# A change to a kernel

A Trainium2 kernel in raw Bass. Each change is traced through the code before it is run; then its result is given, and at the end why.

## The inputs

From the reference program:

~~~python
D_MODEL = 1024
BATCH = 1
SEQ = 1024
DEPTH = 1
CHUNK = 64
Q_BLOCK = 128
HEAD_DIM = 64
SB_HEADS = 8
SW_HEADS = 8
SW_KV_HEADS = 2
SW_GROUP = SW_HEADS // SW_KV_HEADS
SB_WIDTH = SB_HEADS * HEAD_DIM
SW_WIDTH = SW_HEADS * HEAD_DIM
SW_KV_WIDTH = SW_KV_HEADS * HEAD_DIM
MIX_WIDTH = SB_WIDTH + SW_WIDTH
IN_WIDTH = 3 * SB_WIDTH + SW_WIDTH + 2 * SW_KV_WIDTH
IN_SPLITS = [SB_WIDTH, 2 * SB_WIDTH, 3 * SB_WIDTH, 3 * SB_WIDTH + SW_WIDTH,
             3 * SB_WIDTH + SW_WIDTH + SW_KV_WIDTH]
WINDOW = 128
WINDOW_CHUNKS = WINDOW // CHUNK
KV_SPAN = 2 * Q_BLOCK
N_BUCKETS = 32
MAX_DISTANCE = 128
N_EXPERTS = 32
TOP_K = 4
D_FF = 1024
SWIGLU_LIMIT = 7.0
SWIGLU_ALPHA = 1.702
MOE_BLOCK = 128
RMS_EPS = 1e-5
kernel_name = "hybrid_stickbreak_swa_sinks_moe_block"
_drawn_inputs = setup_inputs
def setup_inputs(seed: int = 0) -> dict:
    key = jax.random.key(seed)
    ks = jax.random.split(key, 20)
    f32 = jnp.float32
    n = lambda k, shape, s: (jax.random.normal(k, shape, f32) * s)
    return {
        "x": n(ks[0], (BATCH, SEQ, D_MODEL), 1.0),
        "attn_norm": 1.0 + n(ks[1], (DEPTH, D_MODEL), 0.05),
        "w_in": n(ks[2], (DEPTH, D_MODEL, IN_WIDTH), D_MODEL ** -0.5),
        "b_in": n(ks[3], (DEPTH, IN_WIDTH), 0.02),
        "sb_out_norm": 1.0 + n(ks[4], (DEPTH, SB_WIDTH), 0.05),
        "sw_out_norm": 1.0 + n(ks[5], (DEPTH, SW_WIDTH), 0.05),
        "sinks": n(ks[6], (DEPTH, SW_HEADS), 0.5),
        "rel_bias_table": n(ks[7], (N_BUCKETS, SW_HEADS), 0.5),
        "w_out": n(ks[8], (DEPTH, MIX_WIDTH, D_MODEL), MIX_WIDTH ** -0.5),
        "b_out": n(ks[9], (DEPTH, D_MODEL), 0.02),
        "ffn_norm": 1.0 + n(ks[10], (DEPTH, D_MODEL), 0.05),
        "w_router": n(ks[11], (DEPTH, D_MODEL, N_EXPERTS), D_MODEL ** -0.5),
        "b_router": n(ks[12], (DEPTH, N_EXPERTS), 0.01),
        "w_gate_up": n(ks[13], (DEPTH, N_EXPERTS, D_MODEL, 2 * D_FF), D_MODEL ** -0.5),
        "b_gate_up": n(ks[14], (DEPTH, N_EXPERTS, 2 * D_FF), 0.02),
        "w_down": n(ks[15], (DEPTH, N_EXPERTS, D_FF, D_MODEL), D_FF ** -0.5),
        "b_down": n(ks[16], (DEPTH, N_EXPERTS, D_MODEL), 0.02),
        "final_norm": 1.0 + n(ks[17], (D_MODEL,), 0.05),
    }
def setup_inputs(seed=0):
    import zlib
    import numpy as np
    out = dict(_drawn_inputs(seed))
    spreads = {}
    factors = {'sinks': 6.489, 'b_gate_up': 6.841, 'b_down': 7.836}
    for name, (base, spread) in spreads.items():
        noise = np.random.default_rng([zlib.crc32(name.encode()), seed]).standard_normal(out[name].shape)
        drawn = base * np.exp(spread * noise) if base else spread * noise
        out[name] = __import__('jax').numpy.asarray(drawn.astype(out[name].dtype))
    for name, factor in factors.items():
        out[name] = (out[name] * factor).astype(out[name].dtype)
    return out
~~~

## The kernel

This version passes the check below. Parts that the changes do not touch are left out, as marked.

~~~python
from contextlib import ExitStack
import numpy as np
import concourse.bass as bass
from concourse import mybir
ALU = mybir.AluOpType
ACT = mybir.ActivationFunctionType
AX = mybir.AxisListType
F32 = mybir.dt.float32
F32R = mybir.dt.float32r
BF16 = mybir.dt.bfloat16
I32 = mybir.dt.int32
U32 = mybir.dt.uint32
P = 128
D = 1024
S = 1024
KT = D // P
NT = S // P
HD = 64
NH = 8
FF = 1024
# ... lines 21 to 23 left out
EXTRA = 64
# ... lines 25 to 30 left out
SPAN = 2 * P
# ... lines 32 to 34 left out
QK_CHUNKS, V_CHUNKS = 13, 5
CHUNKS = QK_CHUNKS + V_CHUNKS
W_SLOTS = 4
PAIRS = NH // 2
ORDER = (0, 4, 13, 1, 5, 14, 12, 2, 6, 15, 17, 3, 7, 16, 8, 9, 10, 11)
PAIR_CHUNKS = (3, 6, 10, 14)
FIRST, AHEAD = 3, (4, 4, 4, 3)
V_ORDER = (13, 14, 15, 17, 16)
# ... lines 43 to 48 stand in the diff
C_PAD_ROW = C_TOK_LO + NT
C_HALF = C_PAD_ROW + 2
C_ITEM_NO = C_HALF + 1
C_CODE = C_ITEM_NO + N_OVER
# ... lines 53 to 57 left out
def program(nc, x, attn_norm, w_in, b_in, sb_out_norm, sw_out_norm, sinks, rel_bias_table, w_out, b_out,
# ... lines 59 to 67 left out
    with ExitStack() as ctx:
# ... lines 69 to 83 left out
        ident_b = keep("ident_b", [P, P], BF16)
        causal_b = keep("causal_b", [P, P], BF16)
# ... lines 86 to 94 left out
        sinks_bc = keep("sinks_bc", [P, NH], F32)
        neg_max = keep("neg_max", [P, 2, NH], F32)
        row_sum = keep("row_sum", [P, 2, NH], F32)
# ... lines 98 to 107 left out
        def kb(name, shape, dtype, k):
            return at(name, shape, dtype, k * KB)
# ... lines 110 to 114 left out
        qk_pair = kb("qk_pair", [P, 2, 2, S], F32, 114)
        qk_sw = kb("qk_sw", [P, 5, S], F32, 130)
        v_pair = kb("v_pair", [P, 2, NT, P], F32, 150)
        v_sw = kb("v_sw", [P, NT, P], F32, 158)
        v_t = kb("v_t", [P, 2, 512], F32, 162)
        tA = kb("tA", [P, 2, S], F32, 166)
        tB = kb("tB", [P, 2, S], F32, 174)
        wT = kb("wT", [P, 2, NT, P], F32, 182)
        o_sb = kb("o_sb", [P, NT, 512], F32, 190)
        mix_bc = kb("mix_bc", [P, 2, 512], F32, 110)
        xn = kb("xn", [P, 2, D], F32, 166)
        onehot = kb("onehot", [NE, REL], F32, 174)
        rel_tab = kb("rel_tab", [NE, NH], F32, 176)
        rel_row = kb("rel_row", [NH, REL], F32, 177)
        inb_rows = kb("inb_rows", [CHUNKS, P], F32, 179)
        xt = kb("xt", [P, 3, D], F32, 190)
# ... lines 131 to 138 stand in the diff
        wo_high = kb("wo_high", [P, KT, D], F32R, 18)
        wo_low = kb("wo_low", [P, KT, D], F32R, 50)
        wo_sb = kb("wo_sb", [P, KT, D], F32, 82)
        h2 = kb("h2", [P, D], F32, 82)
        h2T = kb("h2T", [P, KT, P], F32, 86)
# ... lines 144 to 175 left out
        GT = at("GT", [NE, S], F32, Y + 4 * KB)
# ... lines 177 to 189 left out
        bank = ctx.enter_context(nc.psum_tensor("bank", [P, 8, 512], F32))
        ident = cst[:, C_ID:C_ID + P]
        def col(k):
            return st[:, k:k + 1]
# ... lines 194 to 225 left out
        v_done, o_kept = sem("v_done"), sem("o_kept")
        proj_ready, proj_done = sem("proj_ready"), sem("proj_done")
        bias_ready = sem("bias_ready")
        z_ready, ln_done, sum_done = sem("z_ready"), sem("ln_done"), sem("sum_done")
        logw_ready, w_ready = sem("logw_ready"), sem("w_ready")
        wt_psum, wt_done, o_done = sem("wt_psum"), sem("wt_done"), sem("o_done")
# ... lines 232 to 234 left out
        wo_high_ready, wo_split = sem("wo_high_ready"), sem("wo_split")
        mix_high_ready, mix_split = sem("mix_high_ready"), sem("mix_split")
        op_ready, xb_ready, x2_ready, x2_ssq, x2_var, x2_rstd = (
            sem("op_ready"), sem("xb_ready"), sem("x2_ready"), sem("x2_ssq"), sem("x2_var"), sem("x2_rstd"))
# ... lines 239 to 255 left out
        y_ready = sem("y_ready")
        act_passed, dve_passed, pe_passed, sp_passed, pool_passed = (
            sem("act_passed"), sem("dve_passed"), sem("pe_passed"), sem("sp_passed"), sem("pool_passed"))
        fb_ready, fin_sum, fin_ssq, fin_var, fin_rstd, fin_ready = (
# ... lines 260 to 272 stand in the diff
            wide = blocks(u) > 4
            if wide and nxt % 2:
                nxt += 1
            b = nxt % 4
# ... lines 277 to 283 left out
        def z(u):
            n = blocks(u)
            if units[u][2] == "sw":
                return bank[:, u % 2, 0:n * P]
            if n > 4:
                return bank[:, z_bank[u]:z_bank[u] + 2, :].rearrange("p a b -> p (a b)")[:, 0:n * P]
            return bank[:, z_bank[u], 0:n * P]
        HALF_STEPS = 3 * KT
        fill_end, halves_at, at_step = [], {}, 2 * FIRST * HALF_STEPS
        for p in range(PAIRS):
            begin = at_step
            for j in range(16):
                part = range(12) if j < 12 else range(12, 16)
# ... lines 297 to 311 left out
        def add_groups(key, n):
            first_group[key] = len(groups)
            for b in range(0, n, 4):
                groups.append((key, b, min(4, n - b)))
        for n in range(2 * FIRST):
            if v_half(n) is not None:
                add_groups(("v", v_half(n)), 4)
# ... lines 319 to 330 stand in the diff
            return not isinstance(key, int) and key[0] == "mix"
        def groups_through(key):
            n = blocks(key) if isinstance(key, int) else 4
            return first_group[key] + (n + 3) // 4
        def emptied_through(key):
            return sum(not is_mix(g[0]) for g in groups[:groups_through(key)])
        block = ctx.enter_context(nc.Block())
        @block.sync
        def _(sp):
            def load_chunk(at):
# ... lines 341 to 343 left out
                if 8 <= c < 12:
                    for half in range(2):
                        c0 = 1536 + HD * (c - 8 + 4 * half)
                        sp.dma_start(w_st[:, slot, :, HD * half:HD * half + HD],
                                     w_in[:, c0:c0 + HD].rearrange("(k p) f -> p k f", p=P)).then_inc(d_w[slot], 16)
                    return
                c0 = {12: 2048, 17: 2176}.get(c, 128 * c if c < 8 else 1024 + 128 * (c - 13))
                sp.dma_start(w_st[:, slot], w_in[:, c0:c0 + P].rearrange("(k p) f -> p k f", p=P)
                             ).then_inc(d_w[slot], 16)
            for t in range(3):
                sp.dma_start(xt[:, t], x[t * P:(t + 1) * P, :]).then_inc(d_x[t], 16)
                if t == 0:
                    sp.dma_start(cst[:], constants).then_inc(d_const, 16)
                    sp.dma_start(attn_bc[:], attn_norm.to_broadcast([P, D])).then_inc(d_attn, 16)
            small = [
# ... lines 359 to 368 left out
                lambda: sp.dma_start(sinks_bc[:], sinks.to_broadcast([P, NH])).then_inc(d_vb, 16),
# ... lines 370 to 454 left out
            sp.dma_start(final_bc[:], final_norm.rearrange("(a d) -> a d", a=1).to_broadcast([P, D])).then_inc(d_tail, 16)
# ... lines 456 to 463 left out
        def _(pool):
            pool.wait_ge(d_const, 16)
            def rstd(ready, n, done, dst, src):
                pool.wait_ge(ready, n)
                pool.tensor_tensor(dst, src, cst[:, C_HALF:C_HALF + 1], ALU.pow).then_inc(done, 1)
            for t in range(NT):
                rstd(var_done, t + 1, rstd_done, col(16 + t), col(8 + t))
            pool.wait_ge(d_swb, 16)
            pool.wait_ge(rstd_done, NT)
            pool.memset(swbias[0:64, :, 192:256], NEG).then_inc(bias_ready, 1)
            pool.wait_ge(bias_ready, 1)
# ... lines 475 to 488 stand in the diff
            for k in range(2):
                pool.dma_start(acc_dram[S + k * P:S + (k + 1) * P, :], y_sb[:]).then_inc(d_scatter, 16)
            def own(step, ins):
                ins.then_inc(pool_step, 1)
                pool.wait_ge(pool_step, step)
# ... lines 494 to 511 left out
            def add_rows(src, k, parts):
                pool.indirect_dma_start(acc_dram.rearrange("r (q d) -> (r q) d", q=parts), bass.IndirectOffsetOnAxis(
                    ap=scat_idx[:, k:k + 1].bitcast(U32), axis=0), src[:, 0:D // parts], None,
                    compute_op=ALU.add).then_inc(d_scatter, 16)
# ... lines 516 to 566 left out
        def _(pe):
            pe.wait_ge(d_const, 16)
            for t in range(NT):
                pe.wait_ge(xn_done, t + 1)
                for g in range(2):
# ... lines 572 to 577 left out
                    mm.then_inc(xnT_ready, 1)
            pe.wait_ge(d_rel, 32)
            pe.matmul(bank[0:NH, 7, 0:REL], rel_tab[:], onehot[:], start=True, stop=True).then_inc(setup_pe, 1)
# ... lines 581 to 584 left out
            def project_steps(begin, end):
                for step in range(begin, end):
                    c, half, r = step // (2 * HALF_STEPS), step // HALF_STEPS % 2, step % HALF_STEPS
                    n, k = 2 * c + half, r // 3
                    if r == 0:
# ... lines 590 to 594 left out
                        if n >= 1 + early:
                            pe.wait_ge(proj_done, n - early)
                    w_h, w_l = in_high[:, c % 2, k, :], in_low[:, c % 2, k, :]
                    cols = slice(512 * half, 512 * half + 512)
                    a, b = ((w_h, hT_high), (w_l, hT_high), (w_h, hT_low))[r % 3]
                    mm = pe.matmul(bank[:, proj_bank(n), :], a, b[:, k, cols], start=(r == 0), stop=(r == HALF_STEPS - 1))
                    if r == HALF_STEPS - 1:
                        mm.then_inc(proj_ready, 1)
            def wait_group(g):
                if g >= 2:
                    key = groups[g - 2][0]
                    n = sum(is_mix(x[0]) == is_mix(key) for x in groups[:g - 1])
                    if is_mix(key):
                        pe.wait_ge(mix_split, n)
                    else:
                        pe.wait_ge(wt_done, n)
            def turn(key):
# ... lines 612 to 618 stand in the diff
                else:
                    pe.wait_ge(mix_ready, 2 * key[1] + key[2] + 1)
                    src = o_row[:, key[1] % 2, key[2], :]
                for b in range(n):
                    g = first_group[key] + b // 4
                    if b % 4 == 0:
                        wait_group(g)
                    mm = pe.transpose(bank[:, 4 + g % 2, P * (b % 4):P * (b % 4) + P], src[:, P * b:P * b + P], ident)
                    if b % 4 == 3 or b == n - 1:
# ... lines 628 to 676 stand in the diff
                    pe.wait_ge(mix_split, 2 * t + 2)
                    if t == 0:
                        pe.wait_ge(wo_split, KT)
                        pe.wait_ge(logw_ready, SB)
                    else:
                        pe.wait_ge(x2_ready, t)
                for step in steps:
                    k, half = step // 2, step % 2
                    cols = slice(512 * half, 512 * half + 512)
                    m_h, m_l = mix_high[:, t % 2, k, :], mix_low[:, t % 2, k, :]
                    for a, b, first, last in ((m_h, wo_high, k == 0, False), (m_h, wo_low, False, False),
                                              (m_l, wo_high, False, k == KT - 1)):
                        mm = pe.matmul(bank[:, 2 + half, :], a, b[:, k, cols], start=first, stop=last)
                if steps[-1] == 2 * KT - 1:
                    mm.then_inc(op_ready, 1)
            def turn_h2(t, g):
                if g == 0:
                    pe.wait_ge(h2_ready, t + 1)
                if t == 0 and g == 0:
                    pe.wait_ge(d_vb, 48)
                if t >= 1 and g == 0:
                    pe.wait_ge(pos_ready, t)
                if t >= 1 or g >= 1:
                    pe.wait_ge(h2T_ready, 2 * t + g)
                for b in range(4):
                    k = 4 * g + b
                    mm = pe.transpose(bank[:, 7, P * b:P * b + P], h2[:, P * k:P * k + P], ident)
                mm.then_inc(h2T_psum, 1)
            def router(t):
                pe.wait_ge(h2T_ready, 2 * t + 2)
                for k in range(KT):
                    mm = pe.matmul(bank[:, 7, 0:3 * NE], h2T[:, k, :], wrt[:, k:k + 3, :].rearrange("p k e -> p (k e)"),
                                   start=(k == 0), stop=(k == KT - 1))
                mm.then_inc(lg_ready, 1)
            def ranks(t):
                pe.wait_ge(gates_ready, t + 1)
                for s in range(t):
# ... lines 714 to 733 stand in the diff
                    turn(("v", v_half(n)))
            ahead, filled = 0, 2 * FIRST * HALF_STEPS
            for u in range(NU):
                reach = 1 if u >= SB else 3
                while ahead < NU and ahead <= u + (2 if ahead < SB and blocks(ahead) > 4 else 1 if ahead > SB else reach):
                    scores(ahead)
                    ahead += 1
                for m in v_halves_at(u - 1):
                    turn(("v", m))
# ... lines 743 to 757 stand in the diff
            def slots(n, e):
                pe.wait_ge(sel_ready, n + 1)
                for k in range(2):
                    for t in range(NT):
                        mm = pe.matmul(bank[:, 6, 8 * k:8 * k + 6], sel[:, t, P * k:P * k + P],
                                       route[:, t, bass.ds(e, 1), :].rearrange("p a b -> p (a b)"),
                                       start=(t == 0), stop=(t == NT - 1))
                mm.then_inc(slots_psum, 1)
            def turn_rows(n):
                pe.wait_ge(d_gather, 16 * n + 16)
                for b in range(2):
                    for kk in range(4):
                        k = 4 * b + kk
                        mm = pe.transpose(bank[:, 1 + 2 * b, P * kk:P * kk + P], xg[:, 0, P * k:P * k + P], ident)
                    mm.then_inc(xT_psum, 1)
            def turn_extra_rows(n, n_tok):
                with pe.If(n_tok > P):
                    pe.wait_ge(d_gather_over, 16 * n + 16)
                    pe.sem_inc(pe_passed, 1)
                    for k in range(KT):
                        mm = pe.transpose(bank[:, 0, EXTRA * k:EXTRA * k + EXTRA], xg[0:EXTRA, 1, P * k:P * k + P],
                                          cst[0:EXTRA, C_ID:C_ID + EXTRA])
                    mm.then_inc(xo_psum, 1)
# ... lines 781 to 783 left out
            def expert_bias(i, h):
# ... lines 785 to 788 left out
                for g in range(2):
                    c0 = FF * g + HALF * h
                    pe.matmul(bank[:, 2 * h + g, :], pick[:], bias_hl[:, c0:c0 + HALF], start=True, stop=False)
            def hidden(i, h, ks):
                for k in ks:
# ... lines 794 to 800 left out
                    mm.then_inc(unit_used, 1)
# ... lines 802 to 919 left out
        def _(act):
            steps = [0]
            def chain(ins):
                steps[0] += 1
                ins.then_inc(act_step, 1)
                act.wait_ge(act_step, steps[0])
# ... lines 926 to 960 left out
            def empty(key):
                n = blocks(key) if isinstance(key, int) else 4
                for b in range(0, n, 4):
                    g = first_group[key] + b // 4
                    w = min(4, n - b)
                    act.wait_ge(wt_psum, g + 1)
                    src = bank[:, 4 + g % 2, 0:w * P].rearrange("p (k t) -> p k t", k=w)
                    if not isinstance(key, int):
                        m = key[1]
                        p, half = V_ORDER[m // 2] - QK_CHUNKS, m % 2
                        if p >= 2 and p < PAIRS:
                            act.wait_ge(o_done, 16 * (p - 1))
                        dst = v_sw[:, 4 * half:4 * half + 4, :] if p == PAIRS else v_pair[:, p % 2, 4 * half:4 * half + 4, :]
                    else:
                        if b == 0 and key >= 2:
                            act.wait_ge(o_done, key - 1)
                        dst = wT[:, key % 2, b:b + w, :] if key < SB else tD[:, key % 2, 0:w, :]
                    act.copy(dst, src).then_inc(wt_done, 1)
                    if not isinstance(key, int):
                        act.sem_inc(v_done, 1)
# ... lines 981 to 998 left out
            def softplus_tail(u):
                a = tA[:, u % 2, 0:blocks(u) * P]
                act.wait_ge(z_ready, u + 1)
# ... lines 1002 to 1004 left out
                chain(act.activation(a, a, ACT.Exp, scale=-1.0))
                act.activation(a, a, ACT.Ln, bias=1.0).then_inc(ln_done, 1)
            def weights(u):
                i, h, kind = units[u]
                act.wait_ge(logw_ready, u + 1)
                if kind == "sb":
# ... lines 1011 to 1019 stand in the diff
                if part:
                    act.wait_ge(o_row_done, i + 1)
                    src = o_row[:, i % 2, 1]
                else:
                    act.wait_ge(o_kept, SB // 2 - NT + i + 1)
                    if i == 0:
                        act.wait_ge(wo_split, KT)
                    src = o_sb[:, i]
                chain(act.activation(junk[:, 0:512], src, ACT.Square, accum_out=col(24 + n)))
                act.sem_inc(mix_ssq, 1)
            def sink_term(i):
                act.wait_ge(es_in, i + 1)
                act.activation(sw_den[:, 1], sw_den[:, 0], ACT.Exp).then_inc(es_done, 1)
# ... lines 1033 to 1043 left out
            def x2_square(t):
                act.wait_ge(x2_ready, t + 1)
                chain(act.activation(junk[:], x2[:, t % 2], ACT.Square, accum_out=col(t)))
                act.sem_inc(x2_ssq, 1)
            def h2_turned(t, g):
                act.wait_ge(h2T_psum, 2 * t + g + 1)
                if g == 0 and t >= 1:
                    act.wait_ge(lg_ready, t)
                act.copy(h2T[:, 4 * g:4 * g + 4, :], bank[:, 7, :].rearrange("p (k t) -> p k t", k=4)
                         ).then_inc(h2T_ready, 1)
            def soft_gates(t):
                act.wait_ge(ex_in, t + 1)
                act.activation(exl[:], lg[:], ACT.Exp, bias=col(80)).then_inc(ex_done, 1)
            def mix_high_part(t, part):
                g = first_group[("mix", t, part)]
                act.wait_ge(wt_psum, g + 1)
                if t >= 2:
# ... lines 1061 to 1094 stand in the diff
                    act.copy(x_high[:, 4 * b:4 * b + 4, :], bank[:, 1 + 2 * b, :].rearrange("p (k t) -> p k t", k=4)
                             ).then_inc(x_high_ready, 1)
            def extra_rows(n, n_tok):
                with act.If(n_tok > P):
                    act.wait_ge(xo_psum, n + 1)
                    act.copy(xo[:], bank[:, 0, :].rearrange("p (k t) -> p k t", k=KT)).then_inc(xo_ready, 1)
# ... lines 1101 to 1105 left out
            def high_part(i, us):
                for u in us:
                    if u < 2 * KT:
                        act.wait_ge(d_gu[u // 2], 32 * i + 32)
                        src = gu_w[:, u // KT, u % KT, :, :].rearrange("p g f -> p (g f)")
                    else:
                        act.wait_ge(d_dn[u // 2 - KT], 16 * i + 16)
                        src = dn_w[:, u - 2 * KT, :]
                    act.wait_ge(unit_used, UNITS * i + (u + 1))
                    act.copy(w_high[:, u % RING, :], src).then_inc(high_ready, 1)
# ... lines 1116 to 1203 left out
        def _(dve):
            steps = [0]
            def chain(ins):
                steps[0] += 1
                ins.then_inc(dve_step, 1)
                dve.wait_ge(dve_step, steps[0])
# ... lines 1210 to 1215 left out
            def variance(ssq, n, width, dst, src, done):
                dve.wait_ge(ssq, n)
                dve.tensor_scalar(dst, src, 1.0 / width, EPS, ALU.mult, ALU.add).then_inc(done, 1)
            dve.wait_ge(d_attn, 16)
            variance(ssq_done, 1, D, col(8), col(0), var_done)
            def hT_low_part(t):
                for g in range(2):
                    dve.wait_ge(hT_high_done, 2 * t + g + 1)
                    ks, cols = slice(4 * g, 4 * g + 4), slice(P * t, P * t + P)
                    dve.tensor_tensor(hT_low[:, ks, cols], bank[:, 4 + g, :].rearrange("p (k t) -> p k t", k=4),
                                      hT_high[:, ks, cols], ALU.subtract).then_inc(hT_done, 1)
# ... lines 1227 to 1243 left out
            dve.tensor_copy(rel_row[:], bank[0:NH, 7, 0:REL]).then_inc(setup_done, 1)
# ... lines 1245 to 1254 left out
            def stick(u):
# ... lines 1256 to 1259 left out
                if u >= 2:
                    dve.wait_ge(wt_psum, groups_through(u - 2))
                dve.tensor_tensor_scan(tb[:, ::-1], ta[:, ::-1], ta[:, ::-1], 0.0, ALU.add, ALU.max).then_inc(sum_done, 1)
                dve.wait_ge(sum_done, u + 1)
                dve.tensor_tensor(tb, z(u), tb, ALU.subtract).then_inc(logw_ready, 1)
            def keep_out(j):
# ... lines 1266 to 1294 stand in the diff
                                  bank[:, 6, :].rearrange("p (h d) -> p h d", h=NH),
                                  sw_den[:, 3].unsqueeze(2).to_broadcast([P, NH, HD]), ALU.mult
                                  ).then_inc(o_row_done, 1)
            def mix_variance(i, part):
                n = 2 * i + part
                variance(mix_ssq, n + 1, 512, col(24 + n), col(24 + n), mix_var)
            def mix_rows(i, part):
                n = 2 * i + part
                dve.wait_ge(mix_rstd, n + 1)
                if n == 0:
                    dve.wait_ge(d_mix, 32)
                if i >= 2 and part == 0:
                    dve.wait_ge(wt_psum, groups_through(("mix", i - 2, 0)))
                src = o_row[:, i % 2, 1] if part else o_sb[:, i]
                dve.scalar_tensor_tensor(o_row[:, i % 2, part], src, col(40 + n), mix_bc[:, part],
                                         ALU.mult, ALU.mult).then_inc(mix_ready, 1)
            for u in range(SB):
# ... lines 1312 to 1315 left out
                if u >= 4 and u % 2 == 0:
                    keep_out(u // 2 - 2)
            def residual(t):
                dve.wait_ge(op_ready, t + 1)
# ... lines 1320 to 1327 stand in the diff
                    dve.wait_ge(h2T_psum, 2 * t)
                dve.scalar_tensor_tensor(h2[:], x2[:, t % 2], col(64 + t), ffn_bc[:], ALU.mult, ALU.mult
                                         ).then_inc(h2_ready, 1)
            def routing(t):
# ... lines 1332 to 1336 left out
                dve.tensor_scalar(col(80), top8[:, 0:1], -1.0, None, ALU.mult).then_inc(ex_in, 1)
# ... lines 1338 to 1353 left out
                part = [route[:, t, :, 3 + k] for k in range(3)]
# ... lines 1355 to 1362 left out
            def places(t):
                dve.wait_ge(rank_ready, t + 1)
                chain(dve.scalar_tensor_tensor(pos[:, t, :], bank[:, 7, P:P + NE], 1.0, mask_b[:, t, :], ALU.add, ALU.mult))
                chain(dve.tensor_scalar(pos[:, t, :], pos[:, t, :], -1.0, None, ALU.add))
                dve.tensor_copy(GT[:, P * t:P * t + P], bank[0:NE, 7, 2 * P:3 * P]).then_inc(pos_ready, 1)
            def mix_low_part(t, part):
                g = first_group[("mix", t, part)]
                dve.wait_ge(mix_high_ready, 2 * t + part + 1)
# ... lines 1371 to 1413 stand in the diff
            dve.memset(item_tab[:], 0)
            chain(dve.tensor_scalar(first_n[:], cnt[:], float(ITEM), None, ALU.min))
            dve.tensor_copy(item_tab[:, 0:NE], cst[:, C_CODE:C_CODE + NE])
# ... lines 1417 to 1420 left out
            dve.tensor_scalar(bias_raw[:, FF:2 * FF], bias_raw[:, FF:2 * FF], 1.0, None, ALU.add).then_inc(bias_up, 1)
# ... lines 1422 to 1581 left out
    row = np.arange(P)
# ... lines 1583 to 1621 left out
~~~

## The check

Each version is built for the chip and then run in the instruction-level simulator with its race detector on. The run must end, and the outputs must be finite and agree with the reference within bounds. A version can fail by a data race, a semaphore race, a deadlock, NaN or inf, wrong values, a read of memory that it has not written, or a refusal by the build. The simulator fills memory that was never written with NaN and refuses most reads of bytes that still belong to an earlier tile. The race detector takes semaphore waits and drains, with what follows from them, as order. Queue order serves between TensorE's matmuls and transposes, except in the row-tile case below; on another engine it does not order a compute instruction's write after an earlier compute instruction's read, whatever the distance. It also counts as data races, when nothing orders them, two engines on one PSUM bank and 32-partition quadrant, reads included; two matmuls from different row tiles of one tiling mode into one bank and quadrant; and two Pool instructions in which different Q7 cores both read or both write the same 16 partitions, the cores being counted from each operand's start partition. A wait on an engine's compute instruction covers its earlier compute instructions. Most reads of SBUF or PSUM bytes last written under another tensor's name are refused, padding included.

## Change 1, to the kernel above

~~~diff
--- before.py
+++ after.py
@@ -43,6 +43,9 @@
 HALF = 512
 UNITS, RING = 3 * KT, 4
 PARTS = (4, 2)
+BAND = NH // 2
+MIX_TURN = 2 * BAND
+LAST = BAND * (NT - 1) + 20
 C_ID, C_CAUSAL, C_TRI, C_IOTA = 0, P, 2 * P, 3 * P
 C_TOK_HI = C_IOTA + P
 C_TOK_LO = C_TOK_HI + NT
@@ -131,8 +134,8 @@
         attn_bc = kb("attn_bc", [P, D], F32, 202)
         swbias = kb("swbias", [P, NH, SPAN], F32, 114)
         x2 = kb("x2", [P, 2, D], F32, 122)
-        tD = kb("tD", [P, 2, 2, P], F32, 150)
-        tC = kb("tC", [P, 4, SPAN], F32, 162)
+        tD = kb("tD", [P, 2, 4, P], F32, 150)
+        tC = kb("tC", [P, 2, 2 * SPAN], F32, 162)
         mix_high = kb("mix_high", [P, 2, KT, P], F32R, 166)
         mix_low = kb("mix_low", [P, 2, KT, P], F32R, 174)
         o_row = kb("o_row", [P, 2, 2, 512], F32, 182)
@@ -260,13 +263,17 @@
             sem("fb_ready"), sem("fin_sum"), sem("fin_ssq"), sem("fin_var"), sem("fin_rstd"), sem("fin_ready"))
         units = [(i, 2 * p + a, "sb") for p in range(PAIRS) for i in range(NT) for a in range(2)]
         SB = len(units)
-        units += [(i, h, "sw") for i in range(NT) for h in range(NH)]
+        units += [(i, j, "sw") for i in range(NT) for j in range(BAND)]
         NU = len(units)
-        def sw_unit(i, h):
-            return SB + NH * i + h
+        STEPS = NU - SB
+        def sw_last(i):
+            return SB + BAND * i + BAND - 1
+        def tile_at(step, after):
+            t, rest = divmod(step - after, BAND)
+            return t if rest == 0 and 0 <= t < NT else None
         def blocks(u):
             i, _, kind = units[u]
-            return i + 1 if kind == "sb" else min(i + 1, 2)
+            return i + 1 if kind == "sb" else 2 * min(i + 1, 2)
         z_bank, prev = [], []
         holder, nxt = [-1] * 4, 0
         for u in range(SB):
@@ -319,12 +326,14 @@
         for u in range(NU):
             for m in v_halves_at(u - 1):
                 add_groups(("v", m), 4)
+            if tile_at(u - SB, MIX_TURN) is not None:
+                for part in range(2):
+                    add_groups(("mix", tile_at(u - SB, MIX_TURN), part), 4)
             add_groups(u, blocks(u))
-            if u >= SB and (u - SB) % NH == 5 and u - SB >= NH:
+        for step in range(STEPS, LAST):
+            if tile_at(step, MIX_TURN) is not None:
                 for part in range(2):
-                    add_groups(("mix", (u - SB) // NH - 1, part), 4)
-        for part in range(2):
-            add_groups(("mix", NT - 1, part), 4)
+                    add_groups(("mix", tile_at(step, MIX_TURN), part), 4)
         def proj_bank(n):
             return 6 if n < 2 * FIRST and n % 2 else 7
         def is_mix(key):
@@ -475,14 +484,15 @@
             pool.memset(swbias[64:128, :, 0:64], NEG).then_inc(bias_ready, 1)
             pool.wait_ge(bias_ready, 2)
             pool.wait_ge(d_bout, 32)
-            for t in range(NT + 1):
+            for t in range(NT + 2):
                 if t < NT:
                     for n in range(2 * t, 2 * t + 2):
                         rstd(mix_var, n + 1, mix_rstd, col(40 + n), col(24 + n))
+                if t >= 2:
+                    rstd(x2_var, t - 1, x2_rstd, col(64 + t - 2), col(56 + t - 2))
+                if t < NT:
                     pool.wait_ge(d_x2[t % 2], 16 * (t // 2 + 1))
                     pool.tensor_tensor(x2[:, t % 2], x2[:, t % 2], bout_bc[:], ALU.add).then_inc(xb_ready, 1)
-                if t >= 1:
-                    rstd(x2_var, t, x2_rstd, col(64 + t - 1), col(56 + t - 1))
             pool.wait_ge(op_ready, NT)
             pool.memset(y_sb[:], 0.0).then_inc(y_ready, 2)
             pool.wait_ge(y_ready, 2)
@@ -612,7 +622,7 @@
                 n = blocks(key) if isinstance(key, int) else 4
                 if isinstance(key, int):
                     pe.wait_ge(w_ready, key + 1)
-                    src = tB[:, key % 2, :] if key < SB else tC[:, key % 4, :]
+                    src = tB[:, key % 2, :] if key < SB else tC[:, key % 2, :]
                 elif key[0] == "v":
                     pe.wait_ge(proj_done, 2 * ORDER.index(V_ORDER[key[1] // 2]) + key[1] % 2 + 1)
                     src = v_t[:, key[1] % 2]
@@ -628,49 +638,53 @@
                         mm.then_inc(wt_psum, 1)
             def scores(u):
                 i, h, kind = units[u]
-                if kind == "sb":
-                    p = h // 2
-                    if u % 16 == 0:
-                        pe.wait_ge(proj_done, 2 * PAIR_CHUNKS[p])
-                    q, k, r0, k0 = qk_pair[:, p % 2, 0], qk_pair[:, p % 2, 1], HD * (h % 2), 0
-                else:
-                    if u == SB:
-                        pe.wait_ge(proj_done, 2 * CHUNKS)
-                    q, k, r0, k0 = qk_sw[:, h % 4], qk_sw[:, 4], HD * (h // 4), max(i - 1, 0) * P
                 if prev[u] >= 0:
                     pe.wait_ge(logw_ready, prev[u] + 1)
                 cols, out_z = blocks(u) * P, z(u)
+                if kind == "sw":
+                    if u == SB:
+                        pe.wait_ge(proj_done, 2 * CHUNKS)
+                    k0, n = max(i - 1, 0) * P, cols // 2
+                    for a in range(2):
+                        rows = slice(HD * a, HD * a + HD)
+                        mm = pe.matmul(out_z[:, n * a:n * a + n], qk_sw[rows, h, i * P:i * P + P],
+                                       qk_sw[rows, 4, k0:k0 + n], start=True, stop=True)
+                    mm.then_inc(z_ready, 1)
+                    return
+                p = h // 2
+                if u % 16 == 0:
+                    pe.wait_ge(proj_done, 2 * PAIR_CHUNKS[p])
+                q, k, r0 = qk_pair[:, p % 2, 0], qk_pair[:, p % 2, 1], HD * (h % 2)
                 for c0 in range(0, cols, 512):
                     n = min(512, cols - c0)
-                    causal = kind == "sb" and c0 + n == cols
-                    mm = pe.matmul(out_z[:, c0:c0 + n], q[r0:r0 + HD, i * P:i * P + P],
-                                   k[r0:r0 + HD, k0 + c0:k0 + c0 + n], start=True, stop=not causal)
-                if kind == "sb":
-                    mm = pe.matmul(out_z[:, P * i:P * i + P], ident_b[:], causal_b[:], start=False, stop=True)
-                mm.then_inc(z_ready, 1)
+                    pe.matmul(out_z[:, c0:c0 + n], q[r0:r0 + HD, i * P:i * P + P],
+                              k[r0:r0 + HD, c0:c0 + n], start=True, stop=c0 + n < cols)
+                pe.matmul(out_z[:, P * i:P * i + P], ident_b[:], causal_b[:], start=False, stop=True).then_inc(z_ready, 1)
             def values(u):
                 i, h, kind = units[u]
                 pe.wait_ge(wt_done, emptied_through(u))
-                n = blocks(u)
-                if kind == "sb":
-                    p, j = h // 2, u // 2
-                    if u % 16 == 0:
-                        pe.wait_ge(v_done, 2 * (V_ORDER.index(QK_CHUNKS + p) + 1))
-                    if u % 2 == 0 and j >= 1:
-                        pe.wait_ge(o_kept, j)
-                    out_o = bank[:, 6, HD * (h % 2):HD * (h % 2) + HD]
-                else:
+                if kind == "sw":
                     if u == SB:
                         pe.wait_ge(o_kept, SB // 2)
                     if h == 0 and i >= 1:
                         pe.wait_ge(o_row_done, i)
-                    out_o = bank[:, 6, HD * h:HD * h + HD]
+                    n = blocks(u) // 2
+                    for a in range(2):
+                        c0 = HD * (h + BAND * a)
+                        for b in range(n):
+                            mm = pe.matmul(bank[:, 6, c0:c0 + HD], tD[:, u % 2, n * a + b, :],
+                                           v_sw[:, i - n + 1 + b, HD * a:HD * a + HD], start=(b == 0), stop=(b == n - 1))
+                    mm.then_inc(o_done, 1)
+                    return
+                n = blocks(u)
+                p, j, c0 = h // 2, u // 2, HD * (h % 2)
+                if u % 16 == 0:
+                    pe.wait_ge(v_done, 2 * (V_ORDER.index(QK_CHUNKS + p) + 1))
+                if u % 2 == 0 and j >= 1:
+                    pe.wait_ge(o_kept, j)
                 for b in range(n):
-                    if kind == "sb":
-                        lhs, rhs = wT[:, u % 2, b, :], v_pair[:, p % 2, b, HD * (h % 2):HD * (h % 2) + HD]
-                    else:
-                        lhs, rhs = tD[:, u % 2, b, :], v_sw[:, i - n + 1 + b, HD * (h // 4):HD * (h // 4) + HD]
-                    mm = pe.matmul(out_o, lhs, rhs, start=(b == 0), stop=(b == n - 1))
+                    mm = pe.matmul(bank[:, 6, c0:c0 + HD], wT[:, u % 2, b, :], v_pair[:, p % 2, b, c0:c0 + HD],
+                                   start=(b == 0), stop=(b == n - 1))
                 mm.then_inc(o_done, 1)
             def project(t, steps):
                 if steps[0] == 0:
@@ -714,20 +728,31 @@
                     pe.matmul(bank[:, 7, P:P + NE], ones_b[:], mask_b[:, s, :], start=(s == 0), stop=False)
                 pe.matmul(bank[:, 7, P:P + NE], tri_b[:], mask_b[:, t, :], start=(t == 0), stop=True)
                 pe.transpose(bank[0:NE, 7, 2 * P:3 * P], gates[:, t, :], ident).then_inc(rank_ready, 1)
-            def out_stage(t, h):
-                if 2 <= t < NT + 2 and h < 7:
-                    project(t - 2, range(2 + 2 * h, 4 + 2 * h))
-                if 3 <= t < NT + 3 and h in (1, 2):
-                    turn_h2(t - 3, h - 1)
-                if 3 <= t < NT + 3 and h == 4:
-                    router(t - 3)
-                if 1 <= t < NT + 1 and h == 5:
-                    turn(("mix", t - 1, 0))
-                    turn(("mix", t - 1, 1))
-                if 1 <= t < NT + 1 and h == 7:
-                    project(t - 1, range(2))
-                if 3 <= t < NT + 3 and h == 7:
-                    ranks(t - 3)
+            def before_turn(step):
+                t = tile_at(step, MIX_TURN)
+                if t is not None:
+                    turn(("mix", t, 0))
+                    turn(("mix", t, 1))
+                for j in range(1, 4):
+                    t = tile_at(step, 9 + j)
+                    if t is not None:
+                        project(t, range(4 * j, 4 * j + 4))
+            def after_values(step):
+                t = tile_at(step, 16)
+                if t is not None:
+                    turn_h2(t, 0)
+                t = tile_at(step, 17)
+                if t is not None:
+                    turn_h2(t, 1)
+                t = tile_at(step, 9)
+                if t is not None:
+                    project(t, range(4))
+                t = tile_at(step, 17)
+                if t is not None:
+                    router(t)
+                t = tile_at(step, 19)
+                if t is not None:
+                    ranks(t)
             project_steps(0, 2 * FIRST * HALF_STEPS)
             for n in range(2 * FIRST):
                 if v_half(n) is not None:
@@ -743,15 +768,18 @@
                 if u < SB:
                     project_steps(filled, fill_end[u])
                     filled = fill_end[u]
+                else:
+                    before_turn(u - SB)
                 turn(u)
                 if u >= 1:
                     values(u - 1)
                 if u >= SB:
-                    out_stage((u - SB) // NH, (u - SB) % NH)
-            values(NU - 1)
-            for t in range(NT, NT + 3):
-                for h in range(NH):
-                    out_stage(t, h)
+                    after_values(u - SB)
+            for step in range(STEPS, LAST):
+                before_turn(step)
+                if step == STEPS:
+                    values(NU - 1)
+                after_values(step)
             for s in range(NT):
                 mm = pe.matmul(bank[:, 6, 0:NE], ones_b[:], mask_b[:, s, :], start=(s == 0), stop=(s == NT - 1))
             mm.then_inc(rank_ready, 1)
@@ -1011,9 +1039,12 @@
                     a = tB[:, u % 2, 0:blocks(u) * P]
                     act.activation(a, a, ACT.Exp).then_inc(w_ready, 1)
                 else:
-                    a = tC[:, u % 4, 0:blocks(u) * P]
-                    chain(act.activation(a, a, ACT.Exp, bias=neg_max[:, i % 2, h:h + 1],
-                                         accum_out=row_sum[:, i % 2, h:h + 1]))
+                    n = blocks(u) * P // 2
+                    for k in range(2):
+                        a, c = tC[:, u % 2, n * k:n * k + n], h + BAND * k
+                        ins = act.activation(a, a, ACT.Exp, bias=neg_max[:, i % 2, c:c + 1],
+                                             accum_out=row_sum[:, i % 2, c:c + 1])
+                    chain(ins)
                     act.sem_inc(w_ready, 1)
             def mix_square(i, part):
                 n = 2 * i + part
@@ -1061,34 +1092,43 @@
                     act.wait_ge(op_ready, t - 1)
                 act.copy(mix_high[:, t % 2, 4 * part:4 * part + 4, :], bank[:, 4 + g % 2, :].rearrange("p (k t) -> p k t", k=4)
                          ).then_inc(mix_high_ready, 1)
-            def out_stage(t, h):
-                if t == 0:
-                    if h == 0:
+            def out_stage(step):
+                if step < 4:
+                    if step == 0:
                         act.wait_ge(d_wo, 32)
-                    act.copy(wo_high[:, h], wo_sb[:, h]).then_inc(wo_high_ready, 1)
-                if 1 <= t < NT + 1 and h == 0:
-                    sink_term(t - 1)
-                if 1 <= t < NT + 1 and h == 2:
-                    mix_square(t - 1, 0)
-                    mix_square(t - 1, 1)
-                if 3 <= t < NT + 3 and h in (2, 3):
-                    h2_turned(t - 3, h - 2)
-                if 3 <= t < NT + 3 and h == 5:
-                    soft_gates(t - 3)
-                if 1 <= t < NT + 1 and h == 6:
-                    mix_high_part(t - 1, 0)
-                    mix_high_part(t - 1, 1)
-                if 2 <= t < NT + 2 and h == 7:
-                    x2_square(t - 2)
+                    for k in range(2 * step, 2 * step + 2):
+                        act.copy(wo_high[:, k], wo_sb[:, k]).then_inc(wo_high_ready, 1)
+                t = tile_at(step, BAND)
+                if t is not None:
+                    sink_term(t)
+                t = tile_at(step, 5)
+                if t is not None:
+                    mix_square(t, 0)
+                t = tile_at(step, 6)
+                if t is not None:
+                    mix_square(t, 1)
+                t = tile_at(step, MIX_TURN)
+                if t is not None:
+                    mix_high_part(t, 0)
+                    mix_high_part(t, 1)
+                t = tile_at(step, 14)
+                if t is not None:
+                    x2_square(t)
+                t = tile_at(step, 17)
+                if t is not None:
+                    h2_turned(t, 0)
+                    h2_turned(t, 1)
+                t = tile_at(step, 18)
+                if t is not None:
+                    soft_gates(t)
             for u in range(SB, NU):
                 weights(u)
                 if u > SB:
                     empty(u - 1)
-                out_stage((u - SB) // NH, (u - SB) % NH)
+                out_stage(u - SB)
             empty(NU - 1)
-            for t in range(NT, NT + 3):
-                for h in range(NH):
-                    out_stage(t, h)
+            for step in range(STEPS, LAST):
+                out_stage(step)
             def x_high_part(n):
                 for b in range(2):
                     act.wait_ge(xT_psum, 2 * n + (b + 1))
@@ -1266,29 +1306,31 @@
                 dve.wait_ge(o_done, 2 * j + 2)
                 p, i = j // NT, j % NT
                 dve.tensor_copy(o_sb[:, i, P * p:P * p + P], bank[:, 6, 0:P]).then_inc(o_kept, 1)
-            def window(u):
-                i, h, _ = units[u]
-                n = blocks(u) * P
-                tc = tC[:, u % 4, 0:n]
+            def band(u):
+                i, j, _ = units[u]
+                n = blocks(u) * P // 2
                 dve.wait_ge(z_ready, u + 1)
                 if u == SB:
                     dve.wait_ge(bias_ready, 2)
                     dve.wait_ge(v_done, 2 * V_CHUNKS)
-                if u >= SB + 4:
-                    dve.wait_ge(wt_psum, groups_through(u - 4))
-                m = neg_max[:, i % 2, h:h + 1]
-                chain(dve.tensor_tensor_reduce(tc, z(u), swbias[:, h, SPAN - n:SPAN], 1.0, sinks_bc[:, h:h + 1],
-                                               ALU.add, ALU.max, m))
+                if u >= SB + 2:
+                    dve.wait_ge(wt_psum, groups_through(u - 2))
+                for a in range(2):
+                    h, cols = j + BAND * a, slice(n * a, n * a + n)
+                    ins = dve.tensor_tensor_reduce(tC[:, u % 2, cols], z(u)[:, cols], swbias[:, h, SPAN - n:SPAN], 1.0,
+                                                   sinks_bc[:, h:h + 1], ALU.add, ALU.max, neg_max[:, i % 2, h:h + 1])
+                chain(ins)
+                m = neg_max[:, i % 2].rearrange("p (a j) -> p j a", a=2)[:, j, :]
                 dve.tensor_scalar(m, m, -1.0, None, ALU.mult).then_inc(logw_ready, 1)
             def sw_sinks(i):
-                dve.wait_ge(logw_ready, sw_unit(i, 7) + 1)
+                dve.wait_ge(logw_ready, sw_last(i) + 1)
                 dve.tensor_tensor(sw_den[:, 0], sinks_bc[:], neg_max[:, i % 2], ALU.add).then_inc(es_in, 1)
             def sw_rows(i):
                 dve.wait_ge(es_done, i + 1)
-                dve.wait_ge(w_ready, sw_unit(i, 7) + 1)
+                dve.wait_ge(w_ready, sw_last(i) + 1)
                 chain(dve.tensor_tensor(sw_den[:, 2], sw_den[:, 1], row_sum[:, i % 2], ALU.add))
                 chain(dve.reciprocal(sw_den[:, 3], sw_den[:, 2]))
-                dve.wait_ge(o_done, sw_unit(i, 7) + 1)
+                dve.wait_ge(o_done, sw_last(i) + 1)
                 if i >= 2:
                     dve.wait_ge(wt_psum, groups_through(("mix", i - 2, 1)))
                 dve.tensor_tensor(o_row[:, i % 2, 1].rearrange("p (h d) -> p h d", h=NH),
@@ -1320,8 +1362,9 @@
                 dve.wait_ge(xb_ready, t + 1)
                 rows = x2[:, t % 2].rearrange("p (h d) -> p h d", h=2)
                 dve.tensor_tensor(rows, bank[:, 2:4, :], rows, ALU.add).then_inc(x2_ready, 1)
+            def x2_variance(t):
+                variance(x2_ssq, t + 1, D, col(56 + t), col(t), x2_var)
             def normed(t):
-                variance(x2_ssq, t + 1, D, col(56 + t), col(t), x2_var)
                 dve.wait_ge(x2_rstd, t + 1)
                 if t >= 1:
                     dve.wait_ge(d_h2, 16 * t)
@@ -1371,43 +1414,54 @@
                 ks = slice(4 * part, 4 * part + 4)
                 dve.tensor_tensor(mix_low[:, t % 2, ks, :], bank[:, 4 + g % 2, :].rearrange("p (k t) -> p k t", k=4),
                                   mix_high[:, t % 2, ks, :], ALU.subtract).then_inc(mix_split, 1)
-            def out_stage(t, h):
-                if t == 0:
-                    dve.wait_ge(wo_high_ready, h + 1)
-                    dve.tensor_tensor(wo_low[:, h], wo_sb[:, h], wo_high[:, h], ALU.subtract).then_inc(wo_split, 1)
-                    if h == 0:
-                        keep_out(SB // 2 - 1)
-                if 1 <= t < NT + 1 and h == 0:
-                    sw_sinks(t - 1)
-                if 3 <= t < NT + 3 and h == 0:
-                    normed(t - 3)
-                if 1 <= t < NT + 1 and h == 1:
-                    sw_rows(t - 1)
-                if t >= 4 and h == 0:
-                    places(t - 4)
-                if 1 <= t < NT + 1 and h == 3:
-                    mix_variance(t - 1, 0)
-                    mix_variance(t - 1, 1)
-                if 1 <= t < NT + 1 and h == 4:
-                    mix_rows(t - 1, 0)
-                    mix_rows(t - 1, 1)
-                if 3 <= t < NT + 3 and h == 5:
-                    routing(t - 3)
-                if 1 <= t < NT + 1 and h == 6:
-                    mix_low_part(t - 1, 0)
-                    mix_low_part(t - 1, 1)
-                if 2 <= t < NT + 2 and h == 7:
-                    residual(t - 2)
+            def out_stage(step):
+                if step == 0:
+                    keep_out(SB // 2 - 1)
+                if step < 4:
+                    for k in range(2 * step, 2 * step + 2):
+                        dve.wait_ge(wo_high_ready, k + 1)
+                        dve.tensor_tensor(wo_low[:, k], wo_sb[:, k], wo_high[:, k], ALU.subtract).then_inc(wo_split, 1)
+                t = tile_at(step, 20)
+                if t is not None:
+                    places(t)
+                t = tile_at(step, BAND)
+                if t is not None:
+                    sw_sinks(t)
+                t = tile_at(step, 5)
+                if t is not None:
+                    sw_rows(t)
+                t = tile_at(step, 6)
+                if t is not None:
+                    mix_variance(t, 0)
+                    mix_variance(t, 1)
+                t = tile_at(step, 7)
+                if t is not None:
+                    mix_rows(t, 0)
+                    mix_rows(t, 1)
+                t = tile_at(step, MIX_TURN)
+                if t is not None:
+                    mix_low_part(t, 0)
+                    mix_low_part(t, 1)
+                t = tile_at(step, 13)
+                if t is not None:
+                    residual(t)
+                t = tile_at(step, 14)
+                if t is not None:
+                    x2_variance(t)
+                t = tile_at(step, 15)
+                if t is not None:
+                    normed(t)
+                t = tile_at(step, 18)
+                if t is not None:
+                    routing(t)
             keep_out(SB // 2 - 2)
-            window(SB)
+            band(SB)
             for u in range(SB, NU):
                 if u + 1 < NU:
-                    window(u + 1)
-                out_stage((u - SB) // NH, (u - SB) % NH)
-            for t in range(NT, NT + 3):
-                for h in range(NH):
-                    out_stage(t, h)
-            places(NT - 1)
+                    band(u + 1)
+                out_stage(u - SB)
+            for step in range(STEPS, LAST + 1):
+                out_stage(step)
             dve.wait_ge(rank_ready, NT + 1)
             chain(dve.tensor_copy(cnt[:], bank[:, 6, 0:NE]))
             dve.memset(item_base[:], 0.0)
~~~

### Trace

1. The hunks, in order.
- Constants `BAND` = 4, `MIX_TURN` = 8, `LAST` = 4*7+20 = 48.
- `tD` becomes [P,2,4,P], `tC` becomes [P,2,512].
- Sliding-window units halve: 8 tiles x 4 units, each holding heads j and j+4. `blocks` doubles to 2 or 4. `tile_at` and `sw_last` are new.
- `groups` puts the mix turns before unit 4t+8, with a tail for steps 32 to 47.
- Pool: `x2_rstd` for tile t-2 moves between the mix rstds and the bout add, and the loop gains a trip.
- PE: `turn` reads `tC[:, key % 2]`. `scores` and `values` do two heads per unit (banks u%2 and 6). `out_stage` becomes `before_turn` and `after_values`.
- ACT: two Exps per unit and a new step schedule.
- DVE: `band` replaces `window`, `x2_variance` splits from `normed`, and the step schedule is new.

2. Space. `tD` is 2*4*128*4 = 4096 bytes at 150 KB, up from 2048. `tC` stays 4096 bytes at 162 KB. `tD` now covers 150 to 154, all of `v_pair[:, 0]`. Could a stick-breaking unit still be reading it? Pair 3 uses `v_pair[:, 1]` at 154 to 158. `empty(SB)` first does `act.wait_ge(o_done, key - 1)`, which covers values through unit SB-2, so every pair 2 read is over. Unit SB-1 reads only the upper half. No overlap. `v_sw` starts at 158, also clear.

3. Unit indices. Tile 0: `blocks` = 2, 256 columns, n = 128 per head. Tiles 1 to 7: `blocks` = 4, 512 columns, n = 256. `z(u)` gives `bank[:, u % 2, 0:512]`, exactly one bank. `groups_through` gives one group per unit, as 4 blocks fit one group. Each of the matmul outputs is inside one bank.

4. `scores` for u = SB+4 (i=1, j=0). The wait on `logw_ready` for `prev[u]` frees the bank. Then:
`for a in range(2): rows = slice(HD * a, HD * a + HD)`
`mm = pe.matmul(out_z[:, n * a:n * a + n], qk_sw[rows, h, ...], qk_sw[rows, 4, k0:k0 + n], start=True, stop=True)`
Trip a=0: operands start at partition 0, K = 64, columns 0:256 of bank 0, output partitions 0 to 127. Trip a=1: operands start at partition 64, K = 64, columns 256:512 of the same bank 0, the same four quadrants. Question: are these one row tile or two? The row tile follows from the operands' start partition, so the positions are (0,0) and (64,0), both in 64-row tiling. They are different row tiles of one mode.

5. Is anything between them? The only semaphore operation is `mm.then_inc(z_ready, 1)` after the loop, and the only waits come before it. The PSUM page of the Trainium skill says two TensorE writes from different row tiles of one mode into one bank and quadrant collide, and that disjoint columns do not help in such a bank. Queue order is explicitly excepted across row tiles by the check. The removed code chose `HD * (h // 4)` for the rows but put only one head in a unit; head 3 and head 4 fell in banks of opposite parity, and a later unit in the same bank waited on `logw_ready`. In the stick-breaking path the second matmul into a bank is `ident_b` with K = 128, another tiling mode, and the 512-column pieces share rows. So the pair is new here. It occurs at u = SB already: columns 0:128 and 128:256 of bank 0, with rows 0 and 64.

6. The has_written bits: the second `start=True` clears the bank's bits, but the first head's result is a finished single matmul and its data stay. No wrong sum from that. In `values`, all matmuls have K = 128 (`tD` over all partitions), so bank 6 sees one row tile; each head's group closes before the next starts.

7. `band`. Two reduces write disjoint halves of `tC` and neg_max columns j and j+4; `chain(ins)` on the second covers the earlier. The rearrange "p (a j) -> p j a" at j picks those two columns, shape [P,2], step 4. One PSUM input each. The `tC` slot of u-2 is released by `groups_through(u - 2)`. ACT's Exp pair writes disjoint halves and `row_sum` columns, and the chain covers both before `w_ready`.

8. Could a deadlock come first? For tile t, the steps run:
- PE `values` of sw_last at 4t+4, DVE `sw_rows` at 4t+5, ACT `mix_square` at 4t+5 and 4t+6.
- `mix_variance` at 4t+6, `mix_rows` at 4t+7, mix turn at PE step 4t+8.
DVE reaches `mix_rows(t)` after `band(SB+4t+8)`, whose scores PE issues in step 4t+7, since `ahead <= u + 1`. So PE is not yet at the mix turn. At step 4t+8 `turn(u)` needs `mix_split` for the first mix group. ACT copies it in the same step, after `empty(u-1)`, which needs nothing later. DVE's `band(u+1)` has its scores at the head of PE's step. That closes.

9. The residual chain: `project(t)` at 4t+9 to 4t+12, `residual` at 4t+13, `project(t+1, range(4))` waits `x2_ready` t+1 at PE step 4t+13 after `scores(u+1)`, so `band` can proceed. Pool trip t waits `x2_var` t-1, from DVE step 4(t-2)+14 = 4t+6, the same step as mix variance of t and listed after it. Pool gives `mix_rstd` first, then `x2_rstd`; `mix_rows(t)` at 4t+7 precedes nothing it needs. `normed(t-2)` also falls at 4t+7, after it. The x2 reload of tile t stands in left-out SP lines. Its slot's last printed user is `normed(t-2)`, and xb for tile t is wanted only at 4t+13. No cycle in printed lines.

10. Router side: `turn_h2(t,0)` at 4t+16 after `normed` at 4t+15. `turn_h2(t,1)` waits ACT's first copy at 4t+17, which that step provides. `ranks` at 4t+19, `places` at 4t+20. Last tile: 28+20 = 48; DVE loops through LAST inclusive and reaches it, PE ends at step 47 with ranks(7). The counts agree.

11. Weighing. The schedule, slots and indices hold on the printed lines. The fault is in sliding-window `scores`: two 64-row matmuls at rows 0 and 64 into one bank and all its quadrants, with no wait between, for each of 32 units. It is met at the first such unit on every schedule, and the build has no evident reason to refuse it. The forecast is a data race of the PSUM bank kind.

Verdict before the run: it fails with a data race (chance of passing: 4 in 100).

### Result

The version failed with a data race.

~~~text
PsumBankConflict: PSUM bank conflict (core 0): PE WRITE(bank) and the earlier PE WRITE(bank) both use PSUM bank 0, partitions 0-31, and nothing orders them: the earlier instruction is PE instruction #1654 and engine PE is only synchronized with PE instructions through #1644. PSUM collision: two Tensor Engine matmuls from different row tiles (stationary operands at SBUF partitions 0 and 64, tiling mode 64x128) write the same PSUM bank quadrant (partitions 0-127 and 0-127) without ordering. The PE array runs different row tiles of one tiling mode concurrently; on trn2 this is NRT error 1004 (PSUM_COLLISION) at 4 or more fp32 columns per matmul and silently wrong sums at 1-2 columns.
Prior Instruction I-3093 :  PE Matmult wait:S[proj_done]>=36 out=[dt.float32@bank_set:[[4096, 128], [1, 128]]] in=[dt.float32@qk_sw_79_set+4096:[[5120, 64], [1, 128]], dt.float32@qk_sw_79_set:[[5120, 64], [1, 128]]] start_tensor_calc=True stop_tensor_calc=True tile_size=(64, 128) tile_position=(0, 0) 
Current Instruction I-3094 :  PE Matmult out=[dt.float32@bank_set+128:[[4096, 128], [1, 128]]] in=[dt.float32@qk_sw_79_set+331776:[[5120, 64], [1, 128]], dt.float32@qk_sw_79_set+327680:[[5120, 64], [1, 128]]] start_tensor_calc=True stop_tensor_calc=True tile_size=(64, 128) tile_position=(64, 0)  update:S[z_ready]++1
~~~

## Trying a fix

Steps 4 and 5 already found it: I-3093 and I-3094 are the two trips of the head loop in `scores(SB)`, tile positions (0, 0) and (64, 0), bank 0, columns 0:128 and 128:256. A completion wait between them orders the pair without needing another bank.

~~~diff
--- before.py
+++ after.py
@@ -231,4 +231,5 @@
         bias_ready = sem("bias_ready")
         z_ready, ln_done, sum_done = sem("z_ready"), sem("ln_done"), sem("sum_done")
+        half_scored = sem("half_scored")
         logw_ready, w_ready = sem("logw_ready"), sem("w_ready")
         wt_psum, wt_done, o_done = sem("wt_psum"), sem("wt_done"), sem("o_done")
@@ -650,4 +651,7 @@
                         mm = pe.matmul(out_z[:, n * a:n * a + n], qk_sw[rows, h, i * P:i * P + P],
                                        qk_sw[rows, 4, k0:k0 + n], start=True, stop=True)
+                        if a == 0:
+                            mm.then_inc(half_scored, 1)
+                            pe.wait_ge(half_scored, u - SB + 1)
                     mm.then_inc(z_ready, 1)
                     return
~~~

Each of the 32 units adds one count to `half_scored` and waits for exactly that total, so the matmul at row 64 starts after the one at row 0 has completed. Units sharing a bank stay ordered through `logw_ready`. The wait needs only PE's own matmul, so it closes no cycle. One semaphore is added. The remaining risk is a fault the first one hid, likeliest where the wider `tD` or the new schedule meets left-out lines. Chance of passing: 77 in 100.

The patched version passed the check.

The run confirms that ordering the two matmuls of a unit is enough, and that no second fault stood behind the pair in the simulator; the patched version was not run on a chip. The patch cures the fault and keeps the whole change. It gives up queueing the second head's matmul behind the first, since PE now waits for a completion in each of the 32 units. Giving the two heads banks 0 and 1 would also separate them, at the price of the alternation `u % 2`; that was not run.

## Why change 1 failed

The rule is on the PSUM page of the Trainium skill: matmuls from different row tiles of one tiling mode may not write one bank and quadrant unordered. Before the change a sliding-window unit held one head, so it made one matmul, and the next unit in its bank waited on `logw_ready`.

A chip meets the fault too: with 128 or more fp32 columns per matmul, the PSUM page and the message give error 1004.

The trace in hindsight. Step 5 decided it, with the operands of step 4, and it also named the first unit at which the fault shows. Step 9 rested partly on left-out SP lines for the x2 reload, and step 4, like the sentence of the fix on units sharing a bank, on `prev`, whose filling for sliding-window units is not printed. The doubts about `tD` over `v_pair`, the new step schedule and the Pool order are settled for the simulator, since the patched version keeps all three and passes. The trace named no second fault, and the run showed none.

To carry over. When a change packs two matmuls with contraction below 128 into one PSUM bank and 32-partition quadrant, compare the start partitions of their operands: if these differ within one tiling mode, disjoint columns and queue order do not protect that bank and quadrant, while a completion wait between the two does.
